# A change to a kernel

A Trainium2 kernel in Tile for eight cores. Each change is traced through the code before it is run; then its result is given, and at the end why.

## The inputs

From the reference program:

~~~python
D_MODEL = 1024
BATCH = 1
SEQ = 512
DEPTH = 2
DIFF_HEADS = 4
DIFF_DH = 64
DIFF_DV = 2 * DIFF_DH
DIFF_QK = DIFF_HEADS * 2 * DIFF_DH
DIFF_WIDTH = DIFF_HEADS * DIFF_DV
ROPE_THETA = 500000.0
ROPE_DIMS = DIFF_DH // 4
Q_BLOCK = 128
CONV_CH = D_MODEL - DIFF_WIDTH
CONV_WIDTH = 3
RET_HEADS = 4
RET_DK = D_MODEL // RET_HEADS
RET_DV = 2 * RET_DK
RET_QK = RET_HEADS * RET_DK
RET_VW = RET_HEADS * RET_DV
RET_CHUNK = 128
RET_ROPE_THETA = 10000.0
D_FF = ((8 * D_MODEL // 3 + 127) // 128) * 128
EVEN_IN = 2 * DIFF_QK + DIFF_WIDTH + 3 * CONV_CH
ODD_IN = 2 * RET_QK + 2 * RET_VW
N_EVEN = (DEPTH + 1) // 2
N_ODD = DEPTH // 2
DEEPNORM_ALPHA = (2.0 * DEPTH) ** 0.25
DEEPNORM_BETA = (8.0 * DEPTH) ** -0.25
LN_EPS = 1e-5
NEG_INF = -1e30
kernel_name = "hybrid_diffattn_shortconv_retention_macaron"
~~~

The reference program's inputs, by name, type and shape, before any split over the cores:

~~~text
x: bfloat16 [1, 512, 1024]
ln_g: bfloat16 [2, 3, 1024]
ln_b: bfloat16 [2, 3, 1024]
ffn_w_in: bfloat16 [2, 2, 1024, 5632]
ffn_w_out: bfloat16 [2, 2, 2816, 1024]
even_w_in: bfloat16 [1, 1024, 3072]
even_w_out: bfloat16 [1, 1024, 1024]
diff_lambda: bfloat16 [1, 4, 64]
diff_norm_g: bfloat16 [1, 128]
conv_w: bfloat16 [1, 3, 512]
odd_w_in: bfloat16 [1, 1024, 6144]
odd_w_out: bfloat16 [1, 2048, 1024]
ret_norm_g: bfloat16 [1, 2048]
~~~

## The kernel

This version passes the check below. Lines that stand in the diff are not repeated here, as marked.

~~~python
import math
import numpy as np
import ml_dtypes
import concourse.bass as bass
from concourse import mybir
F32 = mybir.dt.float32
I32 = mybir.dt.int32
BF = mybir.dt.bfloat16
O = mybir.AluOpType
A = mybir.ActivationFunctionType
X = mybir.AxisListType.X
G = [list(range(8))]
S = 4
FF = 352
ALPHA = 4.0 ** 0.25
EPS = 1e-5
LAMBDA_INIT = 0.8 - 0.6 * math.exp(-0.3 * 0)
SLOT = 1040
def input_shard_spec():
    return {"ffn_w_out": (None, None, ("core_a", "core_b", "hbm"), None)}
def _tables():
    bf = ml_dtypes.bfloat16
    t = {}
    t["ident"] = np.eye(128, dtype=np.float32).astype(bf)
    q = np.arange(128)
    t["tri"] = np.where(q[None, :] <= q[:, None], 0.0, -1e30).astype(bf)
    sel = (np.arange(128)[:, None] % 16 == np.arange(16)[None, :]).astype(np.float32)
    t["sel"] = np.concatenate([sel, 0.5 * sel], 1).astype(bf)
    t["ones"] = np.concatenate([np.full((128, 128), 1.0 / 1024), np.ones((128, 1))], 1).astype(bf)
    r, tt = np.arange(128) // 16, np.arange(128) % 16
    t["pair"] = ((r[:, None] // 2 == r[None, :] // 2) & (tt[:, None] == tt[None, :])).astype(np.float32).__truediv__(512).astype(bf)
    perm = np.zeros((128, 128), np.float32)
    pos = np.arange(512, dtype=np.float32)
    inv = np.exp(np.float32(-math.log(500000.0)) * np.arange(8, dtype=np.float32) * np.float32(2.0 / 16))
    ang = (pos[:, None] * inv[None, :].astype(np.float32)).astype(np.float64)
    ce, se = np.ones((128, 512)), np.zeros((128, 512))
    for b in (0, 64):
        for i in range(8):
            perm[b + 8 + i, b + i] = -1.0
            perm[b + i, b + 8 + i] = 1.0
            for o in (0, 8):
                ce[b + o + i] = np.cos(ang[:, i])
                se[b + o + i] = np.sin(ang[:, i])
    t["perm"] = perm.astype(bf)
    t["ecs"] = np.concatenate([ce, se], 1).astype(np.float32)
    inv = np.exp(np.float32(-math.log(10000.0)) * np.arange(128, dtype=np.float32) * np.float32(2.0 / 256))
    ang = (pos[None, :] * inv[:, None].astype(np.float32)).astype(np.float64)
    t["ocs"] = np.concatenate([np.cos(ang), np.sin(ang)], 1).astype(np.float32)
    d = np.arange(512)[None, :] - np.arange(128)[:, None]
    dec = []
    for h in range(4):
        lg = math.log1p(-2.0 ** (-5.0 - h))
        dec.append(np.where(d >= 0, np.exp(lg * np.maximum(d, 0)), 0.0) / 16.0)
    t["decay"] = np.concatenate(dec, 0).astype(np.float32)
    return t
def kernel(tc, ins, outs):
    nc = tc.nc
    out = outs[0]
    dram = {k: nc.inline_tensor(v, name=f"tab_{k}") for k, v in _tables().items()}
    pid = nc.sync.partition_id()
    pv = nc.vector.partition_id()
    hd = pid // 2
    half = pid % 2
    oth = nc.s_assert_within(pid + 1 - 2 * half, 0, 7)
    with tc.sbuf_pool(name="const", bufs=1) as cst, \
         tc.sbuf_pool(name="weights", bufs=1) as wp, \
         tc.sbuf_pool(name="state", bufs=1) as stp, \
         tc.sbuf_pool(name="work", bufs=2) as wk, \
# ... lines 69 to 76 stand in the diff
        xin = [ysend[s][:, 0:1024] for s in range(S)]
        win, wout = {}, {}
        def alloc_w(f):
            win[f] = wp.tile([128, 8, 2, 384], BF, name=f"win{f}", tag="win", bufs=3)
            wout[f] = wp.tile([128, 3, 1024], BF, name=f"wout{f}", tag="wout", bufs=3)
            nc.gpsimd.memset(win[f][:, :, :, FF:384], 0.0)
        for f in range(3):
            alloc_w(f)
        def load_win(f, cs):
# ... lines 86 to 159 stand in the diff
        xo = [stp.tile([128, 8, 16], BF, name=f"xo{s}") for s in range(S)]
        for s in range(S):
            nc.gpsimd.memset(ysend[s][:, 1024:SLOT], 0.0)
        neglam = cst.tile([128, 1], F32, name="neglam")
        gvs = cst.tile([128, 1], F32, name="gvs")
        cwf = cst.tile([128, 3], F32, name="cwf")
        ngf = cst.tile([128, 2], F32, name="ngf")
        lng = cst.tile([128, 2, 6, 8], F32, name="lng")
        lab = cst.tile([128, 6, 8], F32, name="lab")
        def prep_ln():
            tp = psA([128, 96], "lnT", BF)
            for i in range(2):
                nc.tensor.transpose(tp[:, i * 48:(i + 1) * 48], lnraw[:, i, :], ident[0:48, 0:48])
            nc.vector.tensor_copy(lng[:].rearrange("p i k c -> p (i k c)"), tp[:])
            nc.vector.tensor_scalar(lab[:], lng[:, 1], ALPHA, None, O.mult)
        def prep_even():
            lp = cst.tile([1, 2, 64], F32, name="lp")
            ls = cst.tile([1, 2], F32, name="ls")
            l1 = cst.tile([1, 1], F32, name="l1")
            on1 = cst.tile([1, 128], F32, name="on1")
            nc.vector.memset(on1[:], 1.0)
            lv = lamr[:].rearrange("o (a b) f -> o a b f", b=2)
            nc.vector.tensor_tensor(lp[:], lv[:, :, 0, :], lv[:, :, 1, :], O.mult)
            nc.vector.reduce_sum(ls[:], lp[:], axis=X)
            nc.scalar.activation(ls[:], ls[:], A.Exp)
            nc.vector.tensor_tensor(l1[:], ls[:, 1:2], ls[:, 0:1], O.subtract)
            nc.vector.tensor_scalar(l1[:], l1[:], -LAMBDA_INIT, None, O.add)
            lb = psA([128, 1], "lamb")
            nc.tensor.matmul(lb[:], on1[:], l1[:], start=True, stop=True)
            nc.vector.tensor_copy(neglam[:], lb[:])
            nc.vector.tensor_scalar(gvs[0:64, :], gv[0:64, :], 1.0 - LAMBDA_INIT, None, O.mult)
            nc.vector.tensor_copy(cwf[64:128, :], cw[64:128, :])
            nc.vector.tensor_scalar(wE[:, :, 0:128], wE[:, :, 0:128], 0.125, None, O.mult)
        def prep_odd():
            nc.vector.tensor_copy(ngf[:], ng[:])
            sm = cst.tile([128, 2, 8], F32, name="wvsum")
            mean = cst.tile([128, 8], F32, name="wvmean")
            nc.vector.reduce_sum(sm[:, 0, :], wO[:, :, 768:1024], axis=X)
            nc.vector.reduce_sum(sm[:, 1, :], wOv[:], axis=X)
            nc.vector.tensor_tensor(mean[:], sm[:, 0, :], sm[:, 1, :], O.add)
            nc.vector.tensor_scalar(mean[:], mean[:], -1.0 / 512, None, O.mult)
            for c in range(8):
                nc.scalar.activation(wO[:, c, 768:1024], wO[:, c, 768:1024], A.Identity, bias=mean[:, c:c + 1])
        def rsqrt(v, shape, tag):
            y = wk.tile(shape, F32, name=f"rs_y{tag}")
            t = wk.tile(shape, F32, name=f"rs_t{tag}")
            nc.vector.tensor_scalar(y[:].bitcast(I32), v.bitcast(I32), -0.5, float(0x5F1FFFF9), O.mult, O.add)
            for k, c in ((0.703952253, 0.703952253 * 2.38924456), (0.5, 1.5)):
                nc.vector.tensor_tensor(t[:], y[:], v, O.mult)
                nc.vector.scalar_tensor_tensor(t[:], t[:], -k, y[:], O.mult, O.mult)
                nc.vector.scalar_tensor_tensor(y[:], t[:], c, y[:], O.add, O.mult)
            return y
        def packed(s):
            xc = wk.tile([128, 8, 128], BF, name="xc", bufs=1)
# ... lines 214 to 222 stand in the diff
                    [(c, i, m) for i in range(2) for m in range(3) for c in range(8)]
            for c, i, m in order:
                first = c == 0 and (m == 0 or not c_outer)
# ... lines 226 to 237 stand in the diff
        def exchange(k, s, scale_half, odd=False, last=False):
            w = SLOT if odd else 1024
            with tc.collective(replica_groups=G, shared_outs=[slots[s][:]], sems=1, stream=f"a{s}") as cc:
# ... lines 241 to 276 stand in the diff
            nc.vector.tensor_tensor(xo[s][:], t2[:], lng[:, 1, k, :].unsqueeze(2).to_broadcast(bc), O.add)
            if not last:
                with tc.collective(replica_groups=G, shared_outs=[xT[s][:]], sems=1, stream=f"g{s}") as cc:
                    inc = cc.remote_dma_broadcast_einops(xT[s][:].rearrange("p r c t -> p r (c t)"),
# ... lines 281 to 288 stand in the diff
                rows = wk.tile([16, 1024], BF, name="rows", bufs=1)
                nc.scalar.copy(rows[:, 0:512], tp[:, 0:512])
                nc.vector.tensor_copy(rows[:, 512:1024], tp[:, 512:1024])
                fin = slots[s]
                with tc.collective(replica_groups=G, shared_outs=[fin[:]], sems=1, stream=f"g{s}") as cc:
                    inc = cc.remote_dma_broadcast_einops(fin[:, 0:1024], rows[:], remote_sem=cc.sems[0], repeat="R t f -> S (R t) f")
                    cc.wait_inc(cc.sems[0], inc, acquire=[fin[:]])
                nc.sync.dma_start(out=out[0, s * 128:(s + 1) * 128, :], in_=fin[:, 0:1024])
        kE = stp.tile([128, 512], BF, name="kE")
        vE = stp.tile([128, S, 128], BF, name="vE")
        uE = stp.tile([128, 514], F32, name="uE")
        nc.gpsimd.memset(uE[64:128, 0:2], 0.0)
# ... lines 301 to 314 stand in the diff
            nc.scalar.copy(vE[:, s, :], vp[:, 0, :])
            bc = [128, 2, 128]
            r1 = wk.tile(bc, F32, name="r1")
# ... lines 318 to 340 stand in the diff
                mm(sc[:, 0:nk], qr[rows, :], kE[rows, 0:nk], True, False)
                mm(sc[:, t0:nk], ident[:], tri[:], False, True)
# ... lines 343 to 370 stand in the diff
            evac_y(y, s)
        kO = stp.tile([128, 2, 512], BF, name="kO")
        vO = stp.tile([128, S, 256], BF, name="vO")
# ... lines 374 to 380 stand in the diff
            gp = psA([128, 512], "gv")
# ... lines 382 to 388 stand in the diff
            cb = ocs[:, t0:nk].unsqueeze(1).to_broadcast(bc)
            sb = ocs[:, 512 + t0:512 + nk].unsqueeze(1).to_broadcast(bc)
            r1 = wk.tile(bc, F32, name="q1", bufs=1)
# ... lines 392 to 412 stand in the diff
                    d = s - kb
# ... lines 414 to 422 stand in the diff
            nc.vector.tensor_copy(ysend[s][:, 1024:1025], ssp[:])
            nc.vector.tensor_tensor(ysend[s][:, 1025:1026], ssp[:], ysend[s][:, 1024:1025], O.subtract)
            y = ps.tile([128, 1024], F32, name="y", tag="Y", bufs=1)
            for n in range(2):
# ... lines 427 to 433 stand in the diff
            for hf, eng in ((0, nc.scalar.copy), (1, nc.vector.tensor_copy)):
# ... lines 435 to 462 stand in the diff
~~~

## The check

Each version is built for the chip and then run in the instruction-level simulator with its race detector on. The run must end, and the outputs must be finite and agree with the reference within bounds. A version can fail by a data race, a semaphore race, a deadlock, NaN or inf, wrong values, a read of memory that it has not written, or a refusal by the build. The simulator fills memory that was never written with NaN and refuses most reads of bytes that still belong to an earlier tile. Tile gives a tile its slot at its first write; tiles of one tag take their slots in the order in which the code first writes them, while other ready work may be reordered; a deadlock over slots is found when the kernel is built.

## Change 1, to the kernel above

~~~diff
--- before.py
+++ after.py
@@ -69,8 +69,9 @@
          tc.psum_pool(name="ps", bufs=1) as ps:
         def psA(shape, name, dt=F32):
             return ps.tile(shape, dt, name=name, tag="A", bufs=4)
+        last_mm = [None]
         def mm(o, l, r, start, stop):
-            nc.tensor.matmul(o, l, r, start=start, stop=stop)
+            last_mm[0] = nc.tensor.matmul(o, l, r, start=start, stop=stop)
         ident = cst.tile([128, 128], BF, name="ident")
         nc.sync.dma_start(out=ident[:], in_=dram["ident"][:])
         ysend = [stp.tile([128, SLOT], BF, name=f"ysend{s}") for s in range(S)]
@@ -86,74 +87,94 @@
             l, j = divmod(f, 2)
             for u in range(2):
                 src = ins["ffn_w_in"][l, j, cs.start * 128:cs.stop * 128, bass.ds(pid * FF + u * 2816, FF)]
-                nc.sync.dma_start(out=win[f][:, cs, u, 0:FF], in_=src.rearrange("(c p) f -> p c f", p=128))
+                dma(win[f][:, cs, u, 0:FF], src.rearrange("(c p) f -> p c f", p=128))
         def load_wout(f):
             l, j = divmod(f, 2)
             src = ins["ffn_w_out"][l, j]
-            nc.sync.dma_start(out=wout[f][:, 0:2, :], in_=src[0:256, :].rearrange("(m p) f -> p m f", p=128))
-            nc.sync.dma_start(out=wout[f][0:96, 2, :], in_=src[256:352, :])
-        nc.sync.dma_start(out=xin[0], in_=ins["x"][0, 0:128, :])
-        load_win(0, slice(0, 2))
-        nc.sync.dma_start(out=xin[1], in_=ins["x"][0, 128:256, :])
-        load_win(0, slice(2, 4))
-        nc.sync.dma_start(out=xin[2], in_=ins["x"][0, 256:384, :])
-        load_win(0, slice(4, 6))
-        nc.sync.dma_start(out=xin[3], in_=ins["x"][0, 384:512, :])
-        load_win(0, slice(6, 8))
-        load_wout(0)
-        def const(name, shape, dt):
-            t = cst.tile(shape, dt, name=f"c_{name}")
-            nc.sync.dma_start(out=t[:], in_=dram[name][:])
-            return t
-        sel = const("sel", [128, 32], BF)
-        ones = const("ones", [128, 129], BF)
+            dma(wout[f][:, 0:2, :], src[0:256, :].rearrange("(m p) f -> p m f", p=128))
+            dma(wout[f][0:96, 2, :], src[256:352, :])
+        pace = [None]
+        def dma(o, i):
+            d = nc.sync.dma_start(out=o, in_=i)
+            if pace[0] is not None:
+                tc.add_manual_dep(d.ins, pace[0].ins.name,
+                                  mybir.DependencyInfo(mybir.DependencyClass.Sync, mybir.DependencyReason.DATA),
+                                  reason="spread the loads")
+        def load_x(s):
+            dma(xin[s], ins["x"][0, s * 128:(s + 1) * 128, :])
+        const_t = {}
+        for name, shape, dt in (("sel", [128, 32], BF), ("ones", [128, 129], BF), ("ecs", [128, 1024], F32),
+                                ("perm", [128, 128], BF), ("tri", [128, 128], BF), ("ocs", [128, 1024], F32),
+                                ("pair", [128, 128], BF)):
+            const_t[name] = cst.tile(shape, dt, name=f"c_{name}")
+        sel, ones, ecs, perm, tri, ocs, pair = (const_t[n] for n in ("sel", "ones", "ecs", "perm", "tri", "ocs", "pair"))
+        def const(name):
+            dma(const_t[name][:], dram[name][:])
         lnraw = cst.tile([48, 2, 128], BF, name="lnraw")
-        nc.sync.dma_start(out=lnraw[:, 0, :], in_=ins["ln_g"].rearrange("d l (c p) -> (d l c) p", p=128))
-        nc.sync.dma_start(out=lnraw[:, 1, :], in_=ins["ln_b"].rearrange("d l (c p) -> (d l c) p", p=128))
+        def load_ln():
+            dma(lnraw[:, 0, :], ins["ln_g"].rearrange("d l (c p) -> (d l c) p", p=128))
+            dma(lnraw[:, 1, :], ins["ln_b"].rearrange("d l (c p) -> (d l c) p", p=128))
         wE = wp.tile([128, 8, 640], BF, name="wE")
         nc.gpsimd.memset(wE[:, :, 384:448], 0.0)
         ew = ins["even_w_in"][0].rearrange("(c p) f -> p c f", p=128)
-        nc.sync.dma_start(out=wE[:, :, 0:128], in_=ew[:, :, bass.ds(hd * 128, 128)])
-        nc.sync.dma_start(out=wE[:, :, 128:256], in_=ew[:, :, bass.ds(hd * 128 + 512, 128)])
-        nc.sync.dma_start(out=wE[:, :, 256:320], in_=ew[:, :, bass.ds(pid * 64 + 2560, 64)])
-        nc.sync.dma_start(out=wE[:, :, 320:384], in_=ew[:, :, bass.ds(pid * 64 + 2048, 64)])
-        nc.sync.dma_start(out=wE[:, :, 448:512], in_=ew[:, :, bass.ds(pid * 64 + 1536, 64)])
-        nc.sync.dma_start(out=wE[:, :, 512:576], in_=ew[:, :, bass.ds(pid * 64 + 1024, 64)])
-        nc.sync.dma_start(out=wE[:, :, 576:640], in_=ew[:, :, bass.ds(oth * 64 + 1024, 64)])
         wEo = wp.tile([128, 1024], BF, name="wEo")
-        nc.sync.dma_start(out=wEo[0:64, :], in_=ins["even_w_out"][0, bass.ds(pid * 64, 64), :])
-        nc.sync.dma_start(out=wEo[64:128, :], in_=ins["even_w_out"][0, bass.ds(pid * 64 + 512, 64), :])
-        ecs = const("ecs", [128, 1024], F32)
-        perm = const("perm", [128, 128], BF)
-        tri = const("tri", [128, 128], BF)
         cw = cst.tile([128, 3], BF, name="cw")
         gv = cst.tile([128, 1], BF, name="gv")
         lamr = cst.tile([1, 4, 64], BF, name="lamr")
-        with nc.allow_non_contiguous_dma(reason="small per-channel vectors"):
-            nc.sync.dma_start(out=cw[64:128, :], in_=ins["conv_w"][0, :, bass.ds(pid * 64, 64)].rearrange("k p -> p k"))
-            nc.sync.dma_start(out=gv[0:64, :], in_=ins["diff_norm_g"][:, bass.ds(half * 64, 64)].rearrange("o p -> p o"))
-        nc.sync.dma_start(out=lamr[:], in_=ins["diff_lambda"][:])
-        load_win(1, slice(0, 8))
-        load_wout(1)
-        load_win(2, slice(0, 8))
-        load_wout(2)
+        def load_even_small():
+            with nc.allow_non_contiguous_dma(reason="small per-channel vectors"):
+                dma(cw[64:128, :], ins["conv_w"][0, :, bass.ds(pid * 64, 64)].rearrange("k p -> p k"))
+                dma(gv[0:64, :], ins["diff_norm_g"][:, bass.ds(half * 64, 64)].rearrange("o p -> p o"))
+            dma(lamr[:], ins["diff_lambda"][:])
         wO = wp.tile([128, 8, 1024], BF, name="wO")
         wOv = wp.tile([128, 8, 256], BF, name="wOv")
         wOo = wp.tile([128, 2, 1024], BF, name="wOo")
         ow = ins["odd_w_in"][0].rearrange("(c p) f -> p c f", p=128)
-        nc.sync.dma_start(out=wO[:, :, 768:1024], in_=ow[:, :, bass.ds(pid * 256 + 2048, 256)])
-        nc.sync.dma_start(out=wOv[:], in_=ow[:, :, bass.ds(oth * 256 + 2048, 256)])
-        nc.sync.dma_start(out=wO[:, :, 0:256], in_=ow[:, :, bass.ds(hd * 256, 256)])
-        nc.sync.dma_start(out=wO[:, :, 256:512], in_=ow[:, :, bass.ds(hd * 256 + 1024, 256)])
-        nc.sync.dma_start(out=wO[:, :, 512:768], in_=ow[:, :, bass.ds(pid * 256 + 4096, 256)])
-        nc.sync.dma_start(out=wOo[:], in_=ins["odd_w_out"][0, bass.ds(pid * 256, 256), :].rearrange("(j p) f -> p j f", p=128))
-        ocs = const("ocs", [128, 1024], F32)
-        pair = const("pair", [128, 128], BF)
         decay = cst.tile([128, 512], F32, name="decay")
-        nc.sync.dma_start(out=decay[:], in_=dram["decay"][bass.ds(hd * 128, 128), :])
         ng = cst.tile([128, 2], BF, name="ng")
-        with nc.allow_non_contiguous_dma(reason="small per-channel vectors"):
-            nc.sync.dma_start(out=ng[:], in_=ins["ret_norm_g"][:, bass.ds(pid * 256, 256)].rearrange("o (j p) -> p (o j)", p=128))
+        def load_odd_small():
+            dma(decay[:], dram["decay"][bass.ds(hd * 128, 128), :])
+            with nc.allow_non_contiguous_dma(reason="small per-channel vectors"):
+                dma(ng[:], ins["ret_norm_g"][:, bass.ds(pid * 256, 256)].rearrange("o (j p) -> p (o j)", p=128))
+        load_x(0)
+        for c in range(0, 8, 2):
+            load_win(0, slice(c, c + 2))
+        load_x(1)
+        const("sel"), const("ones"), load_ln()
+        load_wout(0)
+        load_x(2)
+        load_x(3)
+        MB = 1.0 / (1 << 20)
+        queue = []
+        sent = [0]
+        def later(nbytes, f, *args):
+            queue.append((nbytes, lambda: f(*args)))
+        for o, src in ((0, hd * 128), (128, hd * 128 + 512), (256, pid * 64 + 2560), (320, pid * 64 + 2048),
+                       (448, pid * 64 + 1536), (512, pid * 64 + 1024), (576, oth * 64 + 1024)):
+            w = 128 if o < 256 else 64
+            later(2 * 1024 * w * 2, dma, wE[:, :, o:o + w], ew[:, :, bass.ds(src, w)])
+        later(1 << 17, const, "perm"), later(1 << 15, const, "tri")
+        later(1 << 16, load_even_small)
+        later(1 << 18, lambda: dma(ecs[:, 0:512], dram["ecs"][:, 0:512]))
+        later(1 << 18, lambda: dma(ecs[:, 512:1024], dram["ecs"][:, 512:1024]))
+        later(1 << 17, lambda: dma(wEo[0:64, :], ins["even_w_out"][0, bass.ds(pid * 64, 64), :]))
+        later(1 << 17, lambda: dma(wEo[64:128, :], ins["even_w_out"][0, bass.ds(pid * 64 + 512, 64), :]))
+        def later_ffn(f):
+            for c in range(0, 8, 2):
+                later(360448, load_win, f, slice(c, c + 2))
+            later(720896, load_wout, f)
+        later_ffn(1)
+        for h in (slice(0, 4), slice(4, 8)):
+            later(1 << 18, dma, wO[:, h, 768:1024], ow[:, h, bass.ds(pid * 256 + 2048, 256)])
+            later(1 << 18, dma, wOv[:, h, :], ow[:, h, bass.ds(oth * 256 + 2048, 256)])
+        later_ffn(2)
+        for o, src in ((0, hd * 256), (256, hd * 256 + 1024), (512, pid * 256 + 4096)):
+            for h in (slice(0, 4), slice(4, 8)):
+                later(1 << 18, dma, wO[:, h, o:o + 256], ow[:, h, bass.ds(src, 256)])
+        later(1 << 18, const, "ocs"), later(1 << 15, const, "pair")
+        later(1 << 18, load_odd_small)
+        later(1 << 19, lambda: dma(wOo[:], ins["odd_w_out"][0, bass.ds(pid * 256, 256), :].rearrange("(j p) f -> p j f", p=128)))
+        later_ffn(3)
         xT = [stp.tile([128, 8, 8, 16], BF, name=f"xT{s}") for s in range(S)]
         xa = [stp.tile([128, 8, 16], F32, name=f"xa{s}") for s in range(S)]
         slots = [stp.tile([128, SLOT], BF, name=f"slots{s}") for s in range(S)]
@@ -214,9 +235,11 @@
             nc.vector.tensor_copy(xc[:].rearrange("p c (r t) -> p c r t", r=8), xT[s][:].rearrange("p r c t -> p c r t"))
             return xc
         def evac_y(y, s):
-            nc.scalar.copy(ysend[s][:, 0:512], y[:, 0:512])
-            nc.vector.tensor_copy(ysend[s][:, 512:1024], y[:, 512:1024])
+            for n in range(2):
+                nc.scalar.copy(ysend[s][:, n * 512:(n + 1) * 512], y[:, n * 512:(n + 1) * 512])
+        done = {}
         def ffn(f, s, c_outer=False):
+            yield lat[s], 3200, 700, None
             g = psA([128, 3, 128], "gate")
             u = psA([128, 3, 128], "up")
             order = [(c, i, m) for c in range(8) for i in range(2) for m in range(3)] if c_outer else \
@@ -226,12 +249,14 @@
                 final = c == 7 and (m == 2 or not c_outer)
                 mm((g, u)[i][:, m, :], win[f][:, c, i, m * 128:(m + 1) * 128], xT[s][:, :, c, :], first, final)
             sg = wk.tile([128, 3, 128], F32, name="sg")
-            hT = wk.tile([128, 3, 128], BF, name="hT")
+            hT = wk.tile([128, 3, 128], BF, name=f"hT{s}", tag=f"m1{s}", bufs=1)
             nc.scalar.activation(sg[:], g[:], A.Silu)
-            nc.vector.tensor_tensor(hT[:], u[:], sg[:], O.mult)
+            for m in range(3):
+                nc.vector.tensor_tensor(hT[:, m, :], u[:, m, :], sg[:, m, :], O.mult)
+            yield 500, 1600, 0, None
             y = ps.tile([128, 1024], F32, name="y", tag="Y", bufs=1)
-            for n in range(2):
-                for m in range(3):
+            for m in range(3):
+                for n in range(2):
                     k = 128 if m < 2 else 96
                     mm(y[:, n * 512:(n + 1) * 512], hT[0:k, m, :], wout[f][0:k, m, n * 512:(n + 1) * 512], m == 0, m == 2)
             evac_y(y, s)
@@ -241,36 +266,41 @@
                 inc = cc.remote_dma_broadcast_einops(slots[s][:, 0:w], ysend[s][:, 0:w], remote_sem=cc.sems[0],
                                                      rearrange="R (S t) f -> S (R t) f")
                 cc.wait_inc(cc.sems[0], inc, acquire=[slots[s][:]])
-            zp = ps.tile([128, 512], F32, name="zp", tag="Z", bufs=2)
+            yield 3500, 150, 2300 if odd else 450, None
             sl = sel[:, 16:32] if scale_half else sel[:, 0:16]
             if odd:
+                pp = ps.tile([128, 1], F32, name="pp", tag="Z", bufs=2)
                 for b in range(2):
-                    mm(zp[:, 192:193], pair[:], slots[s][:, 1024 + b:1025 + b], b == 0, b == 1)
+                    mm(pp[:], pair[:], slots[s][:, 1024 + b:1025 + b], b == 0, b == 1)
                 v = wk.tile([128, 1], F32, name="rv")
-                nc.vector.tensor_scalar(v[:], zp[:, 192:193], EPS, None, O.add)
+                nc.vector.tensor_scalar(v[:], pp[:], EPS, None, O.add)
                 rs = rsqrt(v[:], [128, 1], "1")
-                sels = wk.tile([128, 16], BF, name="sels")
+                sels = wk.tile([128, 16], BF, name=f"sels{s}", tag=f"sels{s}", bufs=1)
                 nc.vector.tensor_scalar(sels[:], sl, rs[:], None, O.mult)
                 sl = sels[:]
+                yield 2300, 150, 450, None
+            zp = ps.tile([128, 128], F32, name="zp", tag="Z", bufs=2)
             for c in range(8):
                 mm(zp[:, c * 16:(c + 1) * 16], slots[s][:, c * 128:(c + 1) * 128], sl, True, True)
             zv = zp[:, 0:128].rearrange("p (c t) -> p c t", c=8)
-            zz = wk.tile([128, 8, 2, 16], BF, name="zz")
-            z = wk.tile([128, 8, 16], F32, name="z")
+            zz = wk.tile([128, 8, 2, 16], BF, name=f"zz{s}", tag=f"zz{s}", bufs=1)
+            z = wk.tile([128, 8, 16], F32, name=f"z{s}", tag=f"z{s}", bufs=1)
             nc.vector.tensor_tensor(zz[:, :, 0, :], zv, xa[s][:], O.add)
+            nc.scalar.activation(zz[:, :, 1, :], zz[:, :, 0, :], A.Square)
             nc.vector.tensor_tensor(z[:], zv, xa[s][:], O.add)
-            nc.scalar.activation(zz[:, :, 1, :], zz[:, :, 0, :], A.Square)
+            yield 1000, 280, 2800, None
+            st = ps.tile([128, 32], F32, name="st", tag="Z", bufs=2)
             for c in range(8):
-                mm(zp[:, 128:160], ones[:, 0:128], zz[:, c, :, :].rearrange("p a t -> p (a t)"), c == 0, c == 7)
+                mm(st[:], ones[:, 0:128], zz[:, c, :, :].rearrange("p a t -> p (a t)"), c == 0, c == 7)
             msq = wk.tile([128, 16], F32, name="msq")
             v = wk.tile([128, 16], F32, name="var")
-            nc.scalar.activation(msq[:], zp[:, 128:144], A.Square)
-            nc.vector.tensor_tensor(v[:], zp[:, 144:160], msq[:], O.subtract)
+            nc.scalar.activation(msq[:], st[:, 0:16], A.Square)
+            nc.vector.tensor_tensor(v[:], st[:, 16:32], msq[:], O.subtract)
             nc.vector.tensor_scalar(v[:], v[:], 0.0, EPS, O.max, O.add)
             rstd = rsqrt(v[:], [128, 16], "16")
             bc = [128, 8, 16]
             t1 = wk.tile(bc, F32, name="t1")
-            nc.vector.tensor_tensor(t1[:], z[:], zp[:, 128:144].unsqueeze(1).to_broadcast(bc), O.subtract)
+            nc.vector.tensor_tensor(t1[:], z[:], st[:, 0:16].unsqueeze(1).to_broadcast(bc), O.subtract)
             nc.vector.tensor_tensor(t1[:], t1[:], lng[:, 0, k, :].unsqueeze(2).to_broadcast(bc), O.mult)
             t2 = wk.tile(bc, F32, name="t2")
             nc.vector.tensor_tensor(t2[:], t1[:], rstd[:].unsqueeze(1).to_broadcast(bc), O.mult)
@@ -281,8 +311,10 @@
                                                          xo[s][:].rearrange("p c t -> p (c t)"),
                                                          remote_sem=cc.sems[0], repeat="R p f -> S p R f")
                     cc.wait_inc(cc.sems[0], inc, acquire=[xT[s][:]])
+                lat[s] = 6500
                 nc.vector.scalar_tensor_tensor(xa[s][:], t2[:], ALPHA, lab[:, k, :].unsqueeze(2).to_broadcast(bc), O.mult, O.add)
             else:
+                yield 3500, 150, 600, None
                 tp = psA([16, 1024], "outT", BF)
                 for c in range(8):
                     nc.tensor.transpose(tp[:, c * 128:(c + 1) * 128], xo[s][:, c, :], ident[:])
@@ -301,14 +333,16 @@
         def even(s):
             t0 = s * 128
             nk = t0 + 128
+            yield lat[s], 3000, 2000, ("A", s)
+            done["A", s + 1] = True
             pr = psA([128, 4, 128], "qkc")
+            xc = packed(s)
             for m in range(4):
                 for c in range(8):
                     mm(pr[:, m, :], wE[:, c, m * 128:(m + 1) * 128], xT[s][:, :, c, :], c == 0, c == 7)
             qkb = wk.tile([128, 2, 128], BF, name="qkb")
             nc.scalar.copy(qkb[:], pr[:, 0:2, :])
             vp = psA([128, 3, 128], "vp")
-            xc = packed(s)
             for c in range(8):
                 mm(vp[:, 0, :], xc[:, c, :], wE[:, c, 512:640], c == 0, c == 7)
             mm(vp[:, 1:3, :], perm[:], qkb[:], True, True)
@@ -318,23 +352,26 @@
             r2 = wk.tile(bc, F32, name="r2")
             nc.vector.tensor_tensor(r1[:], pr[:, 0:2, :], ecs[:, t0:nk].unsqueeze(1).to_broadcast(bc), O.mult)
             nc.vector.tensor_tensor(r2[:], vp[:, 1:3, :], ecs[:, 512 + t0:512 + nk].unsqueeze(1).to_broadcast(bc), O.mult)
-            qr = wk.tile([128, 128], BF, name="qr")
+            qr = wk.tile([128, 128], BF, name=f"qr{s}", tag=f"m4{s}", bufs=1)
             nc.vector.tensor_tensor(qr[:], r1[:, 0, :], r2[:, 0, :], O.add)
             nc.vector.tensor_tensor(kE[:, t0:nk], r1[:, 1, :], r2[:, 1, :], O.add)
-            cat = wk.tile([128, 128], BF, name="cat")
+            cat = wk.tile([128, 128], BF, name=f"cat{s}", tag=f"m3{s}", bufs=1)
             cx = wk.tile([128, 128], F32, name="cx")
             hi = slice(64, 128)
             nc.scalar.copy(cx[hi, :], pr[0:64, 2, :])
             nc.vector.tensor_tensor(uE[hi, 2 + t0:2 + nk], pr[hi, 2, :], cx[hi, :], O.mult)
             cy = wk.tile([128, 128], F32, name="cy")
-            nc.vector.tensor_scalar(cy[hi, :], uE[hi, t0:nk], cwf[hi, 0:1], None, O.mult)
-            nc.vector.scalar_tensor_tensor(cy[hi, :], uE[hi, t0 + 1:nk + 1], cwf[hi, 1:2], cy[hi, :], O.mult, O.add)
-            nc.vector.scalar_tensor_tensor(cy[hi, :], uE[hi, t0 + 2:nk + 2], cwf[hi, 2:3], cy[hi, :], O.mult, O.add)
+            ct = wk.tile([128, 128], F32, name="ct")
+            nc.gpsimd.tensor_scalar(cy[hi, :], uE[hi, t0:nk], cwf[hi, 0:1], None, O.mult)
+            for i in (1, 2):
+                nc.gpsimd.tensor_scalar(ct[hi, :], uE[hi, t0 + i:nk + i], cwf[hi, i:i + 1], None, O.mult)
+                nc.gpsimd.tensor_tensor(cy[hi, :], cy[hi, :], ct[hi, :], O.add)
             nc.vector.tensor_tensor(cat[hi, :], pr[hi, 3, :], cy[hi, :], O.mult)
-            mx = wk.tile([128, 2], F32, name="mx")
-            ssum = wk.tile([128, 2], F32, name="ssum")
-            rec = wk.tile([128, 2], F32, name="rec")
-            pb = wk.tile([128, 2, 512], BF, name="pb")
+            yield 1900, 700, 1700, None
+            mx = wk.tile([128, 2], F32, name=f"mx{s}", tag=f"mx{s}", bufs=1)
+            ssum = wk.tile([128, 2], F32, name=f"ssum{s}", tag=f"ssum{s}", bufs=1)
+            rec = wk.tile([128, 2], F32, name=f"rec{s}", tag=f"rec{s}", bufs=1)
+            pb = wk.tile([128, 2, 512], BF, name=f"pb{s}", tag=f"pb{s}", bufs=1)
             for b in range(2):
                 rows = slice(b * 64, b * 64 + 64)
                 sc = psA([128, 512], "sc")
@@ -343,28 +380,32 @@
                 nc.vector.reduce_max(mx[:, b:b + 1], sc[:, 0:nk], axis=X, negate=True)
                 nc.scalar.activation(pb[:, b, 0:nk], sc[:, 0:nk], A.Exp, bias=mx[:, b:b + 1], accum_out=ssum[:, b:b + 1])
             nc.vector.reciprocal(rec[:], ssum[:])
-            dg = wk.tile([128, 2, 128], BF, name="dg")
+            dg = wk.tile([128, 2, 128], BF, name=f"dg{s}", tag=f"m2{s}", bufs=1)
             nc.vector.tensor_scalar(dg[:, 0, :], ident[:], rec[:, 0:1], None, O.mult)
             nc.vector.tensor_scalar(dg[:, 1, :], ident[:], rec[:, 1:2], neglam[:], O.mult, O.mult)
+            yield 3000, 300 + 100 * s, 0, None
             at = psA([128, 512], "at")
             for kb in range(s + 1):
                 for b in range(2):
                     mm(at[:, kb * 128:(kb + 1) * 128], pb[:, b, kb * 128:(kb + 1) * 128], dg[:, b, :], b == 0, b == 1)
-            ats = wk.tile([128, 512], BF, name="ats")
+            ats = wk.tile([128, 512], BF, name=f"ats{s}", tag=f"m1{s}", bufs=1)
             nc.scalar.copy(ats[:, 0:nk], at[:, 0:nk])
+            yield 800, 70 * (s + 1), 1500, None
             av = psA([128, 128], "av")
             for kb in range(s + 1):
                 mm(av[:], ats[:, kb * 128:(kb + 1) * 128], vE[:, kb, :], kb == 0, kb == s)
             sq = wk.tile([128, 128], BF, name="sq")
-            ss = wk.tile([128, 1], F32, name="ss")
+            ss = wk.tile([128, 1], F32, name=f"ss{s}", tag=f"ss{s}", bufs=1)
             nc.scalar.activation(sq[:], av[:], A.Square, accum_out=ss[:])
             nc.vector.tensor_scalar(ss[:], ss[:], 1.0 / 128, EPS, O.mult, O.add)
             rs = rsqrt(ss[:], [128, 1], "1")
-            an = wk.tile([128, 64], BF, name="an")
+            an = wk.tile([128, 64], BF, name=f"an{s}", tag=f"an{s}", bufs=1)
             nc.vector.tensor_scalar(an[:], av[:, 0:64], rs[:], None, O.mult)
+            yield 2800, 70, 150, None
             tp = psA([64, 128], "anT", BF)
             nc.tensor.transpose(tp[:], an[:], ident[:])
             nc.vector.tensor_scalar(cat[0:64, :], tp[:], gvs[0:64, :], None, O.mult)
+            yield 450, 530, 0, None
             y = ps.tile([128, 1024], F32, name="y", tag="Y", bufs=1)
             for n in range(2):
                 mm(y[:, n * 512:(n + 1) * 512], cat[:], wEo[:, n * 512:(n + 1) * 512], True, True)
@@ -374,7 +415,10 @@
         def odd(s):
             t0 = s * 128
             nk = t0 + 128
+            yield lat[s], 4300, 2200, ("B", s)
+            done["B", s + 1] = True
             pr = psA([128, 4, 128], "qk")
+            xc = packed(s)
             for m in range(4):
                 for c in range(8):
                     mm(pr[:, m, :], wO[:, c, m * 128:(m + 1) * 128], xT[s][:, :, c, :], c == 0, c == 7)
@@ -382,7 +426,6 @@
             for m in range(2):
                 for c in range(8):
                     mm(gp[:, m * 128:(m + 1) * 128], wO[:, c, 512 + m * 128:512 + (m + 1) * 128], xT[s][:, :, c, :], c == 0, c == 7)
-            xc = packed(s)
             for c in range(8):
                 mm(gp[:, 256:512], xc[:, c, :], wO[:, c, 768:1024], c == 0, c == 7)
             bc = [128, 4, 128]
@@ -392,21 +435,23 @@
             r2 = wk.tile(bc, F32, name="q2", bufs=1)
             nc.vector.tensor_tensor(r1[:], pr[:], cb, O.mult)
             nc.vector.tensor_tensor(r2[:], pr[:], sb, O.mult)
-            qr = wk.tile([128, 2, 128], BF, name="qro")
-            nc.vector.tensor_tensor(qr[:, 0, :], r1[:, 0, :], r2[:, 1, :], O.subtract)
-            nc.vector.tensor_tensor(qr[:, 1, :], r1[:, 1, :], r2[:, 0, :], O.add)
-            nc.vector.tensor_tensor(kO[:, 0, t0:nk], r1[:, 2, :], r2[:, 3, :], O.subtract)
-            nc.vector.tensor_tensor(kO[:, 1, t0:nk], r1[:, 3, :], r2[:, 2, :], O.add)
+            qr = wk.tile([128, 2, 128], BF, name=f"qro{s}", tag=f"m3{s}", bufs=1)
+            nc.gpsimd.tensor_tensor(qr[:, 0, :], r1[:, 0, :], r2[:, 1, :], O.subtract)
+            nc.gpsimd.tensor_tensor(qr[:, 1, :], r1[:, 1, :], r2[:, 0, :], O.add)
+            nc.gpsimd.tensor_tensor(kO[:, 0, t0:nk], r1[:, 2, :], r2[:, 3, :], O.subtract)
+            nc.gpsimd.tensor_tensor(kO[:, 1, t0:nk], r1[:, 3, :], r2[:, 2, :], O.add)
             nc.scalar.copy(vO[:, s, :], gp[:, 256:512])
-            sg = wk.tile([128, 2, 128], F32, name="sgo")
+            sg = wk.tile([128, 2, 128], F32, name=f"sgo{s}", tag=f"m1{s}", bufs=1)
             nc.scalar.activation(sg[:], gp[:, 0:256].rearrange("p (j t) -> p j t", j=2), A.Silu)
+            yield 900, 140 * (s + 1), 600, None
             sc = psA([128, 512], "sco")
             for kb in range(s + 1):
                 d = s - kb
                 for j in range(2):
                     mm(sc[:, d * 128:(d + 1) * 128], kO[:, j, kb * 128:(kb + 1) * 128], qr[:, j, :], j == 0, j == 1)
-            scb = wk.tile([128, 512], BF, name="scb")
+            scb = wk.tile([128, 512], BF, name=f"scb{s}", tag=f"pb{s}", bufs=1)
             nc.vector.tensor_tensor(scb[:, 0:nk], sc[:, 0:nk], decay[:, 0:nk], O.mult)
+            yield 800, 140 * (s + 1), 500, None
             yv = psA([128, 2, 128], "yv")
             for j in range(2):
                 for kb in range(s + 1):
@@ -414,9 +459,10 @@
                     mm(yv[:, j, :], vO[:, kb, j * 128:(j + 1) * 128], scb[:, d * 128:(d + 1) * 128], kb == 0, kb == s)
             sq = wk.tile([128, 2, 128], BF, name="sqo")
             nc.scalar.activation(sq[:], yv[:], A.Square)
-            zT = wk.tile([128, 2, 128], BF, name="zT")
+            zT = wk.tile([128, 2, 128], BF, name=f"zT{s}", tag=f"m2{s}", bufs=1)
             for j in range(2):
                 nc.vector.scalar_tensor_tensor(zT[:, j, :], yv[:, j, :], ngf[:, j:j + 1], sg[:, j, :], O.mult, O.mult)
+            yield 800, 1100, 200, None
             ssp = psA([128, 1], "ssp")
             for j in range(2):
                 mm(ssp[:], sq[:, j, :], ones[:, 128:129], j == 0, j == 1)
@@ -427,7 +473,10 @@
                 for j in range(2):
                     mm(y[:, n * 512:(n + 1) * 512], zT[:, j, :], wOo[:, j, n * 512:(n + 1) * 512], j == 0, j == 1)
             evac_y(y, s)
-        for s in range(S):
+        lat = [0] * S
+        def stream(s):
+            yield 0, 600, 800, ("T", s)
+            done["T", s + 1] = True
             tp = psA([128, 8, 128], "xTp", BF)
             for c in range(8):
                 nc.tensor.transpose(tp[:, c, :], xin[s][:, c * 128:(c + 1) * 128], ident[:])
@@ -435,28 +484,53 @@
                 cs = slice(hf * 4, hf * 4 + 4)
                 eng(xT[s][:, :, cs, :].rearrange("p r c t -> p c r t"), tp[:, cs, :].rearrange("p c (r t) -> p c r t", r=8))
             nc.vector.tensor_scalar(xa[s][:], xT[s][:, bass.ds(pv, 1), :, :].rearrange("p r c t -> p (r c) t"), ALPHA, None, O.mult)
-        for s in range(S):
-            ffn(0, s, c_outer=s < 2)
+            lat[s] = 1200
+            yield from ffn(0, s, c_outer=s < 2)
             if s == 0:
                 prep_ln()
-            exchange(0, s, True)
-        alloc_w(3)
-        load_win(3, slice(0, 8))
-        load_wout(3)
-        prep_even()
-        for s in range(S):
-            even(s)
-            exchange(1, s, False)
-        for s in range(S):
-            ffn(1, s)
-            exchange(2, s, True)
-        prep_odd()
-        for s in range(S):
-            ffn(2, s)
-            exchange(3, s, True)
-        for s in range(S):
-            odd(s)
-            exchange(4, s, False, odd=True)
-        for s in range(S):
-            ffn(3, s)
-            exchange(5, s, True, last=True)
+            yield from exchange(0, s, True)
+            if s == 0:
+                prep_even()
+            yield from even(s)
+            yield from exchange(1, s, False)
+            yield from ffn(1, s)
+            yield from exchange(2, s, True)
+            yield from ffn(2, s)
+            if s == 1:
+                prep_odd()
+            yield from exchange(3, s, True)
+            yield from odd(s)
+            yield from exchange(4, s, False, odd=True)
+            yield from ffn(3, s)
+            yield from exchange(5, s, True, last=True)
+        for p in ("T", "A", "B"):
+            done[p, 0] = True
+        E = mybir.EngineType
+        with tc.manual_schedule(engines={E.PE, E.Activation, E.DVE, E.Pool, E.SP}):
+            gens = [stream(s) for s in range(S)]
+            nxt, ready = {}, {}
+            for s, g in enumerate(gens):
+                l, p, d, need = next(g)
+                nxt[s], ready[s] = (p, d, need), l
+            t = dve = 0.0
+            credit = 0.0
+            while nxt:
+                s = min((s for s in nxt if nxt[s][2] is None or nxt[s][2] in done), key=lambda s: (max(ready[s], t), ready[s], s))
+                p, d, _ = nxt[s]
+                t = max(t, ready[s]) + p
+                pace[0] = last_mm[0]
+                try:
+                    l, p2, d2, need = next(gens[s])
+                    dve = max(dve, t) + d
+                    nxt[s], ready[s] = (p2, d2, need), max(t + l, dve + 300)
+                except StopIteration:
+                    del nxt[s]
+                credit = t * 1e-3 * 0.2 / MB
+                while queue and credit > sent[0]:
+                    n, f = queue[0]
+                    if 3 not in win and len(queue) <= 5:
+                        alloc_w(3)
+                    queue.pop(0)
+                    sent[0] += n
+                    f()
+            assert not queue
~~~

### Trace

1. Hunks in order.
 - `mm` records `last_mm[0]`. Loads go through `dma`, which adds a Sync dependency on `pace[0]`.
 - Most loads move into `queue` as closures; `alloc_w(3)` moves into the drain loop.
 - `evac_y` runs both halves on ScalarE. `ffn` gets yields, `hT` under tag `m1{s}`, and a swapped m/n loop.
 - `exchange` splits `zp` into `pp`, `zp`, `st` (tag Z, 2 slots), with `sels`, `zz`, `z` per stream.
 - `even` moves the convolution to GpSimd, adds `ct`, and makes most carried tiles per stream.
 - `odd` moves four rotary combines to GpSimd. `sqo` keeps its shared tag with two slots.
 - The tail becomes four generators, interleaved under `tc.manual_schedule`.

2. Is every weight written before it is read? Loads now appear in the program only when `credit > sent[0]`, with credit = 0.2 MiB per µs of model time. Running offsets in MiB:
 - wE 0 to 2.25, perm 2.375, tri 2.406, small vectors 2.469, ecs 2.969, wEo 3.219
 - ffn1 5.281, wO/wOv values 6.281, ffn2 8.344, wO rest 9.844
 - ocs 10.094, pair 10.125, odd small 10.375, wOo 10.875, ffn3 12.938

 An item goes out once credit passes the offset before it, so the small vectors go at 12.03 µs and the last `load_wout(3)` at 61.25 µs.

3. The scheduler by hand, first trips. T for streams 0 to 3 ends at t = 600, 1200, 1800, 2400. The gate/up parts of ffn 0 end at 5600, 8800, 12000, 15200, and the second parts at 16800, 18400, 20000, 21600. Stream 0 reaches `prep_even()` in the trip with t = 23030; the previous drain stood at 22050, credit 4.41. The vectors, wE, ecs and wEo are all out. The first `even(0)` segment is at 32660. `load_wout(1)` needs credit above 4.594, or 22.97 µs, while `ffn(1, 0)` is traced at 70020. By then every queue entry has been sent, so `assert not queue` holds and win[2], win[3], wO and ng precede their readers.

4. `alloc_w(3)` fires when five entries remain, which are exactly the ffn3 loads. Its memset takes the slot of win[0], whose last readers were traced by 15200; wout[0]'s last readers were traced by 21600. That closes on earlier program order. The pad columns FF:384 are still zeroed. The third wout block has 96 rows, and `k = 128 if m < 2 else 96` reads just those.

5. Could `odd(0)` run before `prep_odd()`, which belongs to stream 1? Continuing the trips, the second segment of `ffn(2, 0)` lands at 109960 and that of `ffn(2, 1)` at 111560, where `prep_odd` is traced. ngf and the centred wO therefore exist, and wO's readers in `odd` come after the Identity writes.

6. Causal state across streams: `yield lat[s], 3000, 2000, ("A", s)` waits for `done["A", s]`, set when the previous stream's segment executes. That segment writes kE, vE and uE before its next yield, so stream s+1 is traced after them. B does the same for kO and vO.

7. Does any PSUM tile stay live across a yield? g and u are consumed by Silu and the three multiplies. pr, vp, sc, at, av, gp, yv, zp, st and pp each have all their readers before the following yield; the `zv` additions are both before the 1000 yield. Banks: A 4, Y 2 (4 KiB), Z 2, eight in all. In y the two n groups occupy separate banks, so `m == 0` starts in each do not clear one another. The Trainium skill's PSUM page gives the bank as the free extent of that clear.

8. SBUF tiles across yields: hT, ats, sgo share `m1{s}`; dg, zT share `m2{s}`; cat, qro share `m3{s}`; pb, scb share `pb{s}`. Within one stream each use ends before the next begins. One carried tile is left shared: `sq = wk.tile([128, 2, 128], BF, name="sqo")`. It is written before `yield 800, 1100, 200, None` and read after it by `mm(ssp[:], sq[:, j, :], ...)`.

9. Can three sqo tiles be written before the first is read? The late trips:
 - the yv segment of stream 0 at 143060 (ready again at 146100)
 - stream 1 at 143340 (ready 146600)
 - stream 3's sc segment at 145560
 - stream 2 is ready at 145600, earlier than stream 0's 146100, so its yv segment is traced at 146020
 - stream 0's ssp segment at 147200

 So the third sqo write does precede the first sqo's reader in the text. ScalarE's Square for stream 2 waits for a matmul that is traced later.

10. Is that a cycle? PE order is yv(2), then ssp(0). ssp(0) needs sq of stream 0, written earlier on ScalarE, and an A slot. A tiles run yv(0), yv(1), sc(3), yv(2), ssp(0), so it takes yv(0)'s bank. That bank is freed by stream 0's Square and zT, both ahead of the blocked Square. yv(2) needs scb on VectorE and vO, also earlier. ScalarE therefore waits on PE, while PE waits on nothing behind that Square. With order kept per engine the wait resolves. Stream 3's sqo is written at 148860, after ssp(1) at 148300. If the manual order were one global sequence, the build would report a slot deadlock here. The printed lines name a set of engines, which fits per-engine order, but do not prove it.

11. Pace: `pace[0] = last_mm[0]` is set before `next`, so each paced DMA depends on a matmul earlier in the text. No backward edge arises. In the T trips it is None, and the guard skips it.

12. GpSimd operands: uE, cwf, cy, ct, r1, r2, qr, kO are all SBUF; the PSUM operand `pr[hi, 3, :]` stays on VectorE. The chained GpSimd operations use the same partitions 64 to 127, so no core reads another core's rows. Arithmetic is the same multiply and add in fp32. `zz` is written before its Square, and z is still fp32.

13. Collectives: stream names `a{s}` and `g{s}` stay separate, and all cores trace the same order, since no branch depends on the core. Each slots and xT use is still declared through `shared_outs`. Space grows by several KiB, mainly pb, against a total far under the limit.

14. Weighing: load-before-use, state order and PSUM lifetimes close with wide margins. The riskiest new access is the sqo write in stream 2, closed by ssp(0) being free on PE. The remaining risk is a build-time slot deadlock there. A pass is the likelier forecast.

Verdict before the run: it passes the check (chance of passing: 66 in 100).

### Result

The version passed the check.

## Why change 1 passed

A near version deadlocked:

~~~text
concourse.bass_interp.DeadlockException: Deadlock detected!
Tile cat_1008 (needed by I-1019, InstTensorTensor from kernel.py::367) is waiting for a slot of tag 'cat' (without tag= or offset=, a tile's tag is its name) of pool 'work' (bufs=2); all of that tag's slots are held by cat_813, cat_883.
If the tiles on a line above must be live at the same time, raise bufs= for their tag or give some of them another tag.
Core 0, ins I-1029, InstTensorReduce from kernel.py::378 deadlocked waiting for instruction I-1019, InstTensorTensor from kernel.py::367 to start in instruction I-1029
[cut]
~~~

From that version to this one (the hunks that bear on the fault; 10 others are left out):

~~~diff
--- before.py
+++ after.py
@@ -351,8 +353,8 @@
             nc.vector.tensor_tensor(r1[:], pr[:, 0:2, :], ecs[:, t0:nk].unsqueeze(1).to_broadcast(bc), O.mult)
             nc.vector.tensor_tensor(r2[:], vp[:, 1:3, :], ecs[:, 512 + t0:512 + nk].unsqueeze(1).to_broadcast(bc), O.mult)
-            qr = wk.tile([128, 128], BF, name="qr")
+            qr = wk.tile([128, 128], BF, name=f"qr{s}", tag=f"m4{s}", bufs=1)
             nc.vector.tensor_tensor(qr[:], r1[:, 0, :], r2[:, 0, :], O.add)
             nc.vector.tensor_tensor(kE[:, t0:nk], r1[:, 1, :], r2[:, 1, :], O.add)
-            cat = wk.tile([128, 128], BF, name="cat")
+            cat = wk.tile([128, 128], BF, name=f"cat{s}", tag=f"m3{s}", bufs=1)
             cx = wk.tile([128, 128], F32, name="cx")
             hi = slice(64, 128)
~~~

The easiest break was a tile carried across a yield while other streams run. By the code's own arithmetic, the first three trips that write `cat` are stream 0 at 32660, stream 1 at 35660 and stream 2 at 39640. Stream 0 has then passed only its score segment, at 36640. Its `cat[0:64, :]` write and its last reader, the `wEo` matmul, come at 51430 and 55370.

In the near version `cat` had one tag with two slots. The message says `cat_1008` waits for slots held by `cat_813` and `cat_883`; these are likely the tiles of streams 2, 0 and 1. The blocked `I-1019` is the write `nc.vector.tensor_tensor(cat[hi, :], ...)`. `I-1029`, a `reduce_max` on the same engine, waits behind it, as does stream 0's VectorE write that must precede the release. That closes the cycle, because `tc.manual_schedule` keeps VectorE's written order.

Here `name=f"cat{s}", tag=f"m3{s}", bufs=1` gives each stream its own slot. The only other user of that slot, `qro{s}`, comes after the same stream's `cat` reader. The rule comes from the message and the stated slot rule: a slot is free only after its tile's last access, and no engine order may put that access behind the waiting write. The former kernel needed no such tag, since it wrote each `even(s)` whole before the next.

On a chip. No chip run of this version is shown, and a pass in the simulator leaves that open.

The trace in hindsight. The forecast was right. Step 8 decided it, by putting cat in a per-stream slot, though the trace never ran cat's first three trips.

Recounted from the loop, step 3's 70020 holds and lies after 61.25 µs.

Step 5's 109960 and 111560 hold too, and the first segment of `odd(0)` comes at 127120, so `prep_odd` precedes `odd(0)`.

Step 9 holds: yv(0) is at 143060, yv(1) at 143340, yv(2) at 146020 and ssp(0) at 147200, so the third sqo write does precede the first sqo's reader; stream 3's write, at 148860, follows ssp(1) at 148300.

Step 10's wait of the third Square on ssp(0) therefore does arise, and step 14's "slot deadlock there" was a real risk. It resolves because ssp(0) runs on TensorE and needs nothing behind that Square. Step 10's per-engine order and step 13's "far under the limit" were guesses; the pass bears out the first and shows for the second only that the tiles fit.

To carry over. When a manual schedule interleaves streams, recount the trips for each tile carried across a yield. Check that its tag has a slot for every stream that writes it before the first stream's last access, or, as with `sqo` here, that this access does not wait behind the blocked write on any engine.
